# A change to a kernel

A Trainium2 kernel in Tile. Each change is traced through the code before it is run; then its result is given, and at the end why.

## The inputs

From the reference program:

~~~python
D_MODEL = 1024
BATCH = 1
SEQ = 256
DEPTH = 1
GRID_W = 64
CTX_LEN = 256
N_DIR = 2
CONV_K = 5
CHUNK = 64
EPS = 1e-6
FFN_RES = 0.5
D_FF = 2816
GDN_HEADS = 8
GDN_DK = 128
GDN_DV = 128
GDN_QK = GDN_HEADS * GDN_DK
GDN_V = GDN_HEADS * GDN_DV
MB_INNER = 2 * D_MODEL
MB_HEADDIM = 64
MB_HEADS = MB_INNER // MB_HEADDIM
MB_GROUPS = 2
MB_HPG = MB_HEADS // MB_GROUPS
MB_STATE = 128
MB_XBC = MB_INNER + 2 * MB_GROUPS * MB_STATE
IN_SIZES = (2 * GDN_QK + GDN_V, GDN_V, N_DIR * GDN_HEADS, N_DIR * GDN_HEADS, MB_INNER, MB_XBC, N_DIR * MB_HEADS, 2 * D_MODEL)
D_IN = 2 * GDN_QK + 2 * GDN_V + 2 * N_DIR * GDN_HEADS + MB_INNER + MB_XBC + N_DIR * MB_HEADS + 2 * D_MODEL
kernel_name = "hybrid_gdn_ssd_macaron_prefix"
_first_inputs = setup_inputs
_narrow_inputs = setup_inputs
~~~

The reference program's inputs, by name, type and shape:

~~~text
x: float32 [1, 256, 1024]
c: float32 [1, 1024]
ctx: float32 [1, 256, 1024]
c_ctx: float32 [1024]
w_ada: float32 [1, 1024, 9216]
b_ada: float32 [1, 9216]
norm_g: float32 [1, 3, 1024]
ffn_w_gu: float32 [1, 2, 1024, 5632]
ffn_w_down: float32 [1, 2, 2816, 1024]
w_in: float32 [1, 1024, 10848]
gdn_conv_w: float32 [1, 5, 3072]
gdn_A_log: float32 [1, 2, 8]
gdn_dt_bias: float32 [1, 2, 8]
gdn_norm_g: float32 [1, 128]
mb_conv_w: float32 [1, 5, 2560]
mb_conv_b: float32 [1, 2560]
mb_A_log: float32 [1, 2, 32]
mb_dt_bias: float32 [1, 2, 32]
mb_D: float32 [1, 32]
mb_norm_g: float32 [1, 2048]
w_branch_gdn: float32 [1, 1024, 1024]
w_branch_mb: float32 [1, 2048, 1024]
w_out: float32 [1, 1024, 1024]
final_g: float32 [1024]
~~~

## The kernel

This version passes the check below. Parts that the changes do not touch are left out, as marked.

~~~python
from contextlib import ExitStack
import concourse.bass as bass
import concourse.tile as tile
from concourse import mybir
F32 = mybir.dt.float32
F32R = mybir.dt.float32r
AF = mybir.ActivationFunctionType
ALU = mybir.AluOpType
AX = mybir.AxisListType
PSUM = bass.MemoryType.PSUM
DRAM = bass.MemoryType.DRAM
P = 128
D = 1024
KD = 8
NL = 256
NT = 512
FF = 2816
MF = 22
EPS = 1e-6
TF = (2, 3, 0, 1)
TB = (3, 2, 1, 0)
S4 = 16
BANKS = dict(mm=2, tr=1, ch=2, sd=1, mg=2)
NRAW, NHI, NLO = 4, 3, 3
TAGS = dict(tA=4, tS=3, tL=2, tM=2, tZ=2)
T4 = 2
NCV = 2
POOLC = lambda t, s: False
PLAN = """10/k3 block_decay k6 5/elim 18/g5 13/dts 20/v2 g10 v7 13/m0 14/m1 13/chain_start s0 s1 m2 m3 22/q9
    B_part 27/x17 25/lat_h 22/C_part 30/zB5 g17 zA9 chain_out 13/s2 s3 14/gdn_norm 15/ssd_pre h40 51/y0 gdn_out y1 70/mb_out"""
NG = 5
GQ = 0
SSE = "gvg"
EST = ("t4", "tt")
OFA = 0
WPR = 3
OSQ, YAL = "c4", "gggg"
F2A = ("ch", "sd")
F2T, W2L, HUT = ["mm", "mm", "mg", "mg", "tr", "ch"], "dve", "tZ"
CBT, S0T, XCT = "n8", "ring", "kt"
WAT = [("tt", "tt"), ("tt", "tt"), ("c4", "c4"), ("ring", "ring"), ("s4", "s4"), ("s4", "s4"), ("tt", "tt"), ("c4", "c4")]
DGA, DGB, DGM = "g", "av", "v"
PYD = ("sd", "tr")
XDT = "c4"
YOT = 'tA'
XWT = 'tS'
SSX = "vvvv"
SSY = "vv"
ZK = ()
ZV = 9
L2T = ('ch', 'tr')
GRT = ('c4', 'tt')
BG = (3, 0, 3)
WLO = ("dve", "dve")
TC_KW = dict(schedule_with_timeline_sim=True)
CHUNKS = ((8, 8, 6), (6, 6, 6, 4))
PASSES = (((0, 8), (8, 8), (16, 2), (18, 4)), ((0, 6), (6, 6), (12, 6), (18, 4)))
SQE = "gvgv"
NF = 3
LDA = 4
VL = XL = QL = ("dve",)
BL = ("dve",)
WOK = 0
WO0 = 0
MB4 = False
PSS = ("ch",)
PYO = ("mg", "ch")
L2A = (4,)
L2R = 2
WSP = ()
SQS = ("aaaa", "gaga")
KLO = ("dve", "dve")
KSP = 4
NB = (1, 3, 5, 7)
KCV = ("tt", 4)
PGT = ("sd",)
L2B = ("tr",)
KL = ("dve",)
MDE = 'vg'
BDE = "vg"
ADA_PE = [(0, 1), (2, 0)]
ADA_G = [(k, 1) for k in range(8)]
def body(tc, I, out, dbg=None):
    nc = tc.nc
    with ExitStack() as ctx:
        Kernel(tc, ctx, I, out, dbg).run()
class Ks:
    def __init__(self, kern, nk, n, name, dt=F32R, lazy=False, tag="s4"):
        w = min(nk, 1024 // n)
        self.new = lambda: (kern.s4 if tag == "s4" else kern.tt)([P, w, n], name, dt)
        self.t = [None if lazy else self.new() for _ in range(-(-nk // w))]
        self.w = w
    def __getitem__(self, k):
        if self.t[k // self.w] is None:
            self.t[k // self.w] = self.new()
        return self.t[k // self.w][:, k % self.w]
class Packed:
    def __init__(self, t):
        self.t = t
    def __getitem__(self, k):
        j = k // 2
        return self.t[j // 2 * 2][:, k % 2, NL * (j % 2):NL * (j % 2) + NL]
class Ring:
    def __init__(self, kern, nslots, name, tag="s4"):
        if tag == "s4":
            t = [kern.s4([P, 2, 512], f"{name}{i}") for i in range(nslots)]
        else:
            t = [kern.tp.tile([P, 2, 512], F32, tag=tag, bufs=nslots, name=f"{name}{i}") for i in range(nslots)]
        self.b = [x[:, j] for x in t for j in range(2)]
        self.i = 0
    def __call__(self, shape=None):
        a = self.b[self.i % len(self.b)]
        self.i += 1
        if shape is None:
            return a
        if len(shape) == 2:
            return a[:, 0:shape[1]]
        return a[:, 0:shape[1] * shape[2]].rearrange("p (a b) -> p a b", a=shape[1])
class Kernel:
    def __init__(self, tc, ctx, I, out, dbg):
        self.tc, self.nc, self.I, self.out = tc, tc.nc, I, out
        self.dbg = dbg or (lambda name, ap: None)
        pool = lambda name, bufs=1, **kw: ctx.enter_context(tc.tile_pool(name=name, bufs=bufs, **kw))
        self.cp = pool("const")
        self.wp = pool("wts")
        self.sp = pool("data")
        self.tp = pool("tmp")
        self.pm = pool("psm", space=PSUM)
        self.ps = pool("pss", space=PSUM)
        self.dp = pool("scr", space=DRAM)
        self.wprio = 2000000
        self.na = 0
        self.nst = 0
    def const(self, shape, name, dt=F32):
        return self.cp.tile(shape, dt, name=name)
    def load_const(self, name, shape, bcast=False):
        t = self.const(shape, name)
        src = self.I[name]
        self.nc.sync.dma_start(t, src.to_broadcast(shape) if bcast else src)
        return t
    def s4(self, shape, name, dt=F32):
        return self.sp.tile(shape, dt, tag="s4", bufs=S4, name=name)
    def prio(self, p):
        self.tc.cur_priority = 1000000 * p
    def t4(self, shape, name, dt=F32, bufs=3):
        return self.tp.tile(shape, dt, tag="t4", bufs=T4, name=name)
    def t2(self, shape, name, dt=F32, tag="tA"):
        return self.tp.tile(shape, dt, tag=tag, bufs=TAGS[tag], name=name)
    def mmp(self, shape=(P, 512), name="acc"):
        return self.pm.tile(list(shape), F32, tag="mm", bufs=BANKS["mm"], name=name)
    def mm4(self, i, shape=(P, 512), name="acc"):
        return self.mmp(shape, name) if i % 4 < 2 else self.smp(shape, name, "mg")
    def smp(self, shape=(P, 512), name="psx", tag="tr"):
        return self.ps.tile(list(shape), F32, tag=tag, bufs=BANKS[tag], name=name)
    def unit(self, src, eng="dve", ahead=True, slots=None):
        nc = self.nc
        n = src.shape[-1]
        keep, self.tc.cur_priority = self.tc.cur_priority, self.wprio if ahead else self.tc.cur_priority
        raw = self.raw([P, n], "raw")
        (nc.gpsimd if eng == "pool" and GQ else nc.sync).dma_start(raw, src)
        if slots:
            hi, lo = slots([P, n], "whk", F32R), slots([P, n], "wlk", F32R)
        else:
            hi = self.wp.tile([P, n], F32R, tag="whi", bufs=NHI, name="whi")
            lo = self.wp.tile([P, n], F32R, tag="wlo", bufs=NLO, name="wlo")
        nc.scalar.copy(hi, raw)
        w = n // (2 if eng in WSP or eng == "both" else 1)
        engs = dict(pool=[nc.gpsimd], dve=[nc.vector], both=[nc.gpsimd, nc.vector])[eng]
        for i, c in enumerate(range(0, n, w)):
            engs[i % len(engs)].tensor_tensor(lo[:, c:c + w], raw[:, c:c + w], hi[:, c:c + w].bitcast(F32), op=ALU.subtract)
        if ahead:
            self.wprio = self.tc.cur_priority
            self.tc.cur_priority = keep
        return hi, lo
    def raw(self, shape, name):
        return self.wp.tile(shape, F32, tag="raw", bufs=NRAW, name=name)
    def mm3(self, acc, wh, wl, xh, xl, start, stop):
        mm = self.nc.tensor.matmul
        mm(acc, wh, xh, start=start, stop=False)
        mm(acc, wh, xl, start=False, stop=False)
        mm(acc, wl, xh, start=False, stop=stop)
    def run(self):
        self.prio(1)
        self.setup()
        h = self.norm_h(0, NT, self.ada_first())
        self.ffn(0, h, NT, self.ada_rest())
        self.hF = self.const([P, KD, NL], "hF")
        self.mixer(self.norm_h(1, NT))
        self.ffn(1, None, NL, None)
        self.final()
    def setup(self):
        nc, I = self.nc, self.I
        cr = [self.t4([1, D], "crow") for _ in range(2)]
        for i in range(2):
            nc.scalar.dma_start(cr[i], I["crow"][:, i])
        spk = self.const([P, 112], "spk")
        nc.scalar.dma_start(spk, I["spk"])
        cT = spk[:, 0:16].rearrange("p (k s) -> p k s", s=2)
        self.norm_g = spk[:, 16:40].rearrange("p (i k) -> p i k", k=KD)
        self.b_ada = spk[:, 40:112]
        self.x = [Ks(self, KD, NL, "xl", F32), Ks(self, KD, NL, "xc", F32)]
        for i, n in enumerate(("xl", "xc")):
            for j in range(2):
                nc.sync.dma_start(self.x[i].t[j], I[n][:, 4 * j:4 * j + 4])
        ones = self.ones = self.const([P, P], "ones")
        nc.vector.memset(ones, 1.0)
        self.mhalf = self.const([P, 1], "mhalf")
        nc.vector.memset(self.mhalf, -0.5)
        self.cTs = self.const([P, KD, 2], "cTs")
        nc.scalar.activation(self.cTs, cT, AF.Silu)
        self.cs = [self.kt([P, D], "cs") for _ in range(2)]
        for i in range(2):
            for j in range(2):
                pc = self.mm4(2 * i + j)
                nc.tensor.matmul(pc, ones[0:1], cr[i][:, 512 * j:512 * j + 512], start=True, stop=True)
                nc.scalar.activation(self.cs[i][:, 512 * j:512 * j + 512], pc, AF.Silu)
        self.junk = self.t4([P, D], "junk")
        def tri(name, op, sign):
            t = self.const([P, P], name)
            nc.gpsimd.affine_select(out=t, in_=ones, pattern=[[-sign, P]], base=0, channel_multiplier=sign,
                                    compare_op=op, fill=0.0)
            return t
        self.ident = tri("ident", ALU.is_equal, 1)
        self.UT = tri("UT", ALU.is_ge, -1)
        self.LT = tri("LT", ALU.is_ge, 1)
        self.ada = [self.const([P, 72], "ada_l"), self.const([P, 40], "ada_c")]
    def ada_col(self, w, s, out, pool=False):
        if pool:
            pr = self.t4([P, D], "adap")
            self.nc.gpsimd.tensor_tensor(pr, w, self.cs[s], op=ALU.mult)
            self.nc.scalar.activation(pr, pr, AF.Copy, accum_out=out)
            return
        self.nc.vector.tensor_tensor_reduce(
            out=self.junk, in0=w, in1=self.cs[s], scale=1.0, scalar=0.0,
            op0=ALU.mult, op1=ALU.add, accum_out=out)
    def ada_first(self):
        nc, V = self.nc, self.nc.vector
        ad = self.const([P, KD, 2, 2], "ada0")
        sc = self.const([P, KD, 2], "sc0")
        pa = self.smp([P, KD, 2, 2], "pada", "ch")
        loads = []
        base = self.tc.cur_priority
        def load():
            k = len(loads)
            if k < KD:
                loads.append([self.tp.tile([P, 2, 512], F32, tag="ring", bufs=3, name="wada").rearrange("p a b -> p (a b)")
                              if t == "ring" else getattr(self, t)([P, D], "wada") for t in WAT[k]])
                keep, self.tc.cur_priority = self.tc.cur_priority, base + 100000 * k
                for c in range(2):
                    nc.sync.dma_start(loads[k][c], self.I["wada01"][k, c])
                self.tc.cur_priority = keep
        for k in range(LDA):
            load()
        for k in range(KD):
            w = loads[k]
            self.tc.cur_priority = base + 100000 * k + 100
            for c in range(2):
                if (k, c) in ADA_PE:
                    for q in range(KD):
                        nc.tensor.matmul(pa[:, k, c], w[c][:, q * P:q * P + P], self.cTs[:, q], start=q == 0, stop=q == KD - 1)
            for c in range(2):
                a = ad[:, k, c]
                b = self.b_ada[:, 8 * c + k:8 * c + k + 1].to_broadcast([P, 2])
                if (k, c) in ADA_PE:
                    V.tensor_tensor(a, pa[:, k, c], b, op=ALU.add)
                    continue
                self.ada_col(w[c], 0, a[:, 0:1])
                if (k, c) in ADA_G:
                    self.ada_col(w[c], 1, a[:, 1:2], True)
                else:
                    self.ada_col(w[c], 1, a[:, 1:2])
                V.tensor_tensor(a, a, b, op=ALU.add)
            V.scalar_tensor_tensor(out=sc[:, k], in0=ad[:, k, 1], scalar=1.0,
                                   in1=self.norm_g[:, 0, k:k + 1].to_broadcast([P, 2]), op0=ALU.add, op1=ALU.mult)
            load()
            self.tc.cur_priority = base + 100000 * k + 1000
            yield sc[:, k], ad[:, k, 0]
    def ada_rest(self):
        nc = self.nc
        def gen():
            for t in range(16, 72):
                w = self.raw([P, D], "wadat")
                nc.sync.dma_start(w, self.I["wadaT"][t - 16])
                for s in range(2 if t < 40 else 1):
                    self.ada_col(w, s, self.ada[s][:, t:t + 1], POOLC(t, s))
                if t in (23, 39, 47, 71):
                    lo = {23: 16, 39: 24, 47: 40, 71: 48}[t]
                    for s in range(2 if t < 40 else 1):
                        a = self.ada[s][:, lo:t + 1]
                        nc.vector.tensor_tensor(a, a, self.b_ada[:, lo:t + 1], op=ALU.add)
                yield
        return gen()
    def rsqrt(self, out, in_, scale, eps):
        self.nc.vector.tensor_scalar(out=out, in0=in_, scalar1=scale, scalar2=eps, op0=ALU.mult, op1=ALU.add)
        mh = self.mhalf
        if len(out.shape) == 3:
            mh = mh.rearrange("p (a o) -> p a o", o=1)
        self.nc.gpsimd.tensor_tensor(out, out, mh.to_broadcast(list(out.shape)), op=ALU.pow)
    def rstd_rows(self, streams, name, tag="sd"):
        nc = self.nc
        nt = 2 * len(streams)
        nst = self.nst
        ps = self.smp([P, nt], "pss", "sd")
        parts = []
        for i, s in enumerate(streams):
            a = self.t2([P, 2, NL], "sqa")
            b = self.t2([P, 2, NL], "sqb")
            if nt == 4:
                for j in range(4):
                    xj = self.x[s].t[j // 2][:, 2 * (j % 2):2 * (j % 2) + 2]
                    q = a if j == 0 else b
                    if SQS[i][j] == "a":
                        nc.scalar.activation(q, xj, AF.Square)
                    else:
                        nc.gpsimd.tensor_tensor(q, xj, xj, op=ALU.mult)
                    if j:
                        nc.vector.tensor_tensor(a, a, q, op=ALU.add)
                    if 0 < j < 3:
                        b = self.t2([P, 2, NL], "sqb", tag=("tM", "tZ", "tS", "tS")[2 * i + j - 1])
                nc.vector.tensor_tensor(a[:, 0], a[:, 0], a[:, 1], op=ALU.add)
                sums = (a[:, 0],)
            else:
                for k in range(KD):
                    q = a[:, 0] if k == 0 else b[:, k % 2]
                    nc.scalar.activation(q, self.x[s][k], AF.Square)
                    if 0 < k < KD - 1:
                        (nc.gpsimd if SQE[nst] == "g" else nc.vector).tensor_tensor(a[:, 0], a[:, 0], q, op=ALU.add)
                sums = (a[:, 0], q)
            self.nst += nt == 2
            nst = self.nst
            parts += [(q[:, t * P:t * P + P], 2 * i + t) for q in sums for t in range(2)]
        for i, (q, t) in enumerate(parts):
            nc.tensor.matmul(ps[:, t:t + 1], q, self.ones[:, 0:1], start=i == 0, stop=i == len(parts) - 1)
        r = self.const([P, nt], name)
        self.rsqrt(r, ps, 1.0 / D, EPS)
        pr = self.smp([P, nt * P], "psr", tag)
        for t in range(nt):
            nc.tensor.matmul(pr[:, t * P:t * P + P], r[:, t:t + 1].to_broadcast([P, P]), self.ident, start=True, stop=True)
        return pr
    def mod_cols(self, i, n):
        ns = n // NL
        sc = self.const([P, KD, ns], f"sc{i}")
        sh = self.const([P, KD, ns], f"sh{i}")
        self.sh2 = sh
        for s in range(ns):
            a = self.ada[s]
            self.nc.vector.scalar_tensor_tensor(out=sc[:, :, s], in0=a[:, 24 * i + 8:24 * i + 16], scalar=1.0,
                                                in1=self.norm_g[:, i], op0=ALU.add, op1=ALU.mult)
            self.nc.vector.tensor_copy(sh[:, :, s], a[:, 24 * i:24 * i + 8])
        for k in range(KD):
            yield sc[:, k], sh[:, k]
    def norm_h(self, i, n, mods=None):
        nc = self.nc
        hH = Ks(self, KD, n, f"hH{i}", F32R, True)
        hL = Ks(self, KD, n, f"hL{i}", F32R, True)
        if i == 1:
            groups = [((s,), self.rstd_rows((s,), f"rstd{i}{s}", "ch")) for s in (1, 0)]
        else:
            ss = (0, 1) if n == NT else (0,)
            groups = [(ss, self.rstd_rows(ss, f"rstd{i}"))]
        if i == 2:
            rrow = self.t2([P, NL], "rrow", tag="tL")
            nc.scalar.copy(rrow, groups[0][1])
            yield rrow
            mods = self.mods2
        mods = list(self.mod_cols(i, n)) if mods is None else mods
        for ss, r in groups:
            g0 = NL * ss[0]
            g1 = g0 + NL * len(ss)
            for k, (sc, sh) in enumerate(mods):
                t = self.t2([P, g1 - g0], "ht")
                for s in ss:
                    a, b = NL * s, NL * s + NL
                    u = t[:, a - g0:b - g0]
                    nc.vector.scalar_tensor_tensor(out=u, in0=self.x[s][k], scalar=sc[:, s:s + 1],
                                                   in1=r[:, a - g0:b - g0], op0=ALU.mult, op1=ALU.mult)
                    nc.scalar.activation(hH[k][:, a:b], u, AF.Identity, bias=sh[:, s:s + 1])
                    if i == 1 and s == 0:
                        nc.scalar.activation(self.hF[:, k], u, AF.Identity, bias=sh[:, s:s + 1])
                    nc.vector.scalar_tensor_tensor(out=hL[k][:, a:b], in0=u, scalar=sh[:, s:s + 1],
                                                   in1=hH[k].bitcast(F32)[:, a:b], op0=ALU.add, op1=ALU.subtract)
                yield hH, hL, k, slice(g0, g1)
    def scaled_h(self):
        nc = self.nc
        mods = self.mods2 = list(self.mod_cols(2, NL))
        sh = self.sh2
        N1 = NL + 2
        H = [self.s4([P, 3, N1], f"xH{j}", F32R) for j in range(3)]
        L = [self.s4([P, 3, N1], f"xL{j}", F32R) for j in range(3)]
        for j in range(3):
            n = min(3, KD - 3 * j)
            src = sh[:, 3 * j:3 * j + n, 0:1].to_broadcast([P, n, 2])
            nc.scalar.copy(H[j][:, 0:n, NL:N1], src)
            nc.vector.tensor_tensor(L[j][:, 0:n, NL:N1], src, H[j].bitcast(F32)[:, 0:n, NL:N1], op=ALU.subtract)
        for k, (sc, _) in enumerate(mods):
            h, l = H[k // 3][:, k % 3], L[k // 3][:, k % 3]
            nc.scalar.activation(h[:, 0:NL], self.x[0][k], AF.Copy, scale=sc[:, 0:1])
            nc.vector.scalar_tensor_tensor(out=l[:, 0:NL], in0=self.x[0][k], scalar=sc[:, 0:1],
                                           in1=h.bitcast(F32)[:, 0:NL], op0=ALU.mult, op1=ALU.subtract)
            yield h, l, k
    def all_h(self, gen):
        for hH, hL, k, cols in gen:
            pass
        return hH, hL
    def normed(self, acc):
        u = self.t2([P, NL], "hu", tag=HUT)
        b = self.t2([P, 1], "hb", tag=HUT)
        self.nc.vector.tensor_tensor(u, acc[:, 0:NL], self.rrow, op=ALU.mult)
        self.nc.scalar.copy(b, acc[:, NL:NL + 1])
        return u, b
    def ffn(self, i, hg_, n, bg):
        nc, I = self.nc, self.I
        wgu, wdn = I[f"wgu{i}"], I[f"wdn{i}"]
        streams = [(0, 0, NL)] + ([(1, NL, NT)] if n == NT else [])
        gcol = 16 if i == 0 else 64
        hg = []
# ... lines 417 to 419 left out
        if nf:
            tags = ["mm", "mm", "mg", "mg", "tr", "ch"] if i == 0 else F2T
            w = n + 2 * i
            first = [self.mmp([P, w]) if t == "mm" else self.smp([P, w], "acc", t) for t in tags[:nf]]
# ... lines 424 to 441 left out
        spare = list(F2A)
        for ch in CHUNKS[i]:
            aH, aL = Ks(self, ch, n, "aH"), Ks(self, ch, n, "aL", tag="tt")
            for m in range(ch):
                if first:
                    acc, first = first[0:2], first[2:]
# ... lines 448 to 474 left out
            if m0 == 0:
                for s, a, b in streams:
                    g = self.const([P, KD], f"hg{i}{s}")
                    nc.vector.tensor_scalar(out=g, in0=self.ada[s][:, gcol:gcol + 8], scalar1=0.5, scalar2=None,
                                            op0=ALU.mult)
                    hg.append(g)
            for k0, nk in ((k0, nk) for k0, nk in PASSES[i] if m0 <= k0 < m0 + ch):
                units = {}
                for grp in ([(1,), (0,)] if i == 0 and k0 + nk == MF else [tuple(range(len(streams)))]):
                    g0, g1 = NL * grp[0], NL * grp[-1] + NL
                    for t in range(8 * nk):
# ... lines 486 to 498 left out
                        if k == nk - 1:
                            for s in grp:
                                xs = self.x[s][m]
                                nc.vector.scalar_tensor_tensor(out=xs, in0=acc[:, NL * s - g0:NL * s - g0 + NL], scalar=hg[s][:, m:m + 1],
                                                               in1=xs, op0=ALU.mult, op1=ALU.add)
            m0 += ch
        if bg is not None:
            for _ in bg:
                pass
    def final(self):
        nc = self.nc
        fg = self.fg
        r = self.rstd_rows((0,), "rstdf")
        for k in range(KD):
            nc.scalar.activation(self.x[0][k], self.x[0][k], AF.Copy, scale=fg[:, k:k + 1])
        for j in range(4):
            y = self.t2([P, 2, NL], "y")
            nc.vector.tensor_tensor(y, self.x[0].t[j // 2][:, 2 * (j % 2):2 * (j % 2) + 2],
                                    r.rearrange("p (o n) -> p o n", o=1).to_broadcast([P, 2, NL]), op=ALU.mult)
            (nc.sync, nc.scalar)[j % 2].dma_start(self.out[:, 2 * j:2 * j + 2], y)
    def proj(self, name, u, hH, hL, n, lo="dve"):
        wh, wl = self.unit(self.I[name][u], lo)
        acc = self.mmp([P, n])
        for k in range(KD):
            sl = slice(k * P, k * P + P)
            self.mm3(acc, wh[:, sl], wl[:, sl], hH[k][:, 0:n], hL[k][:, 0:n], k == 0, k == KD - 1)
        return acc
    def whole(self, src):
        keep, self.tc.cur_priority = self.tc.cur_priority, self.wprio
        raw = self.raw([P, src.shape[-1]], "raw")
        self.nc.sync.dma_start(raw, src)
        self.wprio = self.tc.cur_priority
        self.tc.cur_priority = keep
        return raw
    def projf(self, name, u):
        w = self.whole(self.I[name][u])
        acc = self.mmp([P, NL])
        for k in range(KD):
            self.nc.tensor.matmul(acc, w[:, k * P:k * P + P], self.hF[:, k], start=k == 0, stop=k == KD - 1)
        return acc
    def conv_silu(self, acc, n, cw, outt=None, bias=None, cv=None):
        nc = self.nc
        R = n // 64
        cv = cv or self.cv
        buf = self.cbuf[self.ncb % len(self.cbuf)]
        self.ncb += 1
        a3 = acc.rearrange("p (r c) -> p r c", c=64)
        nc.scalar.copy(buf[:, 0:R, 2:66], a3)
        if R == 8:
            nc.scalar.copy(buf[:, 5:8, 0:2], a3[:, 4:7, 62:64])
            nc.scalar.copy(buf[:, 4:7, 66:68], a3[:, 5:8, 0:2])
        u = cv([P, n])
        u3 = u.rearrange("p (r c) -> p r c", c=64)
# ... lines 552 to 560 left out
    def mixer(self, hg):
        nc, I = self.nc, self.I
        wu = [self.abd_unit()] + [self.unit(I["wk"][h], KLO[h], slots=(self.c4, self.t4)[h]) for h in range(2)]
        accs = [self.mmp([96, NT]), self.mmp(), self.smp(name="acc", tag="mg")]
        late = []
        for hH, hL, k, cols in hg:
            for i, ((wh, wl), a) in enumerate(zip(wu, accs)):
# ... lines 568 to 572 left out
                else:
                    self.mm3(*arg)
        for _, _, arg in sorted(late, key=lambda x: x[:2]):
            self.mm3(*arg)
        self.hH, self.hL = hH, hL
        self.xsd = self.dp.tile([P, KD, NL], F32, name="xsd")
# ... lines 579 to 584 left out
        self.cv = Ring(self, NCV, "cv")
        take = lambda g, n=1: [next(g, None) for _ in range(n)]
        zB, zA, g, k = self.zB_gen(), self.zA_gen(), self.g_gen(), self.keys(accs[1:])
        G = dict(k=k, g=g, zB=zB, zA=zA, v=self.values(), x=self.xs_gen(), q=self.q_gen(), h=self.ssd_all())
        T = {}
# ... lines 590 to 609 left out
    def mix_setup(self):
        nc, V = self.nc, self.nc.vector
        self.ncb = self.ne = 0
        self.cbuf = [self.const([P, 8, 68], f"cbuf{i}") for i in range(2)]
        for b in self.cbuf:
            nc.gpsimd.memset(b, 0.0)
        cp = self.t2([P, 265], "cpk")
        nc.sync.dma_start(cp, self.I["cpk"])
        cc = self.const([P, 265], "cc")
        V.tensor_scalar(out=cc[:, 0:241], in0=cp[:, 0:241], scalar1=0.5, scalar2=None, op0=ALU.mult)
# ... lines 620 to 628 left out
        dt = lambda shape, name: self.dp.tile(shape, F32, name=name)
# ... lines 630 to 640 left out
    def abd_unit(self):
        nc = self.nc
        keep, self.tc.cur_priority = self.tc.cur_priority, self.wprio
        raw = self.raw([P, KD * 96], "rawabd")
        nc.sync.dma_start(raw, self.I["wabd"])
        wh = self.wp.tile([P, KD * 96], F32R, tag="whi", bufs=NHI, name="whabd")
        nc.scalar.copy(wh, raw)
        wl = self.wp.tile([P, KD * 96], F32R, tag="wlo", bufs=NLO, name="wlabd")
        nc.vector.tensor_tensor(wl, raw, wh.bitcast(F32), op=ALU.subtract)
        self.wprio = self.tc.cur_priority
        self.tc.cur_priority = keep
        return wh, wl
    def softplus(self, sp, e, z2, x):
        nc, V = self.nc, self.nc.vector
        V.tensor_scalar(out=e, in0=x, scalar1=-1.0, scalar2=None, op0=ALU.mult)
        V.tensor_tensor(e, e, x, op=ALU.min)
        nc.scalar.activation(e, e, AF.Exp)
        V.tensor_scalar(out=sp, in0=e, scalar1=2.0, scalar2=None, op0=ALU.add)
        V.reciprocal(sp, sp)
        V.tensor_tensor(e, e, sp, op=ALU.mult)
        V.tensor_tensor(z2, e, e, op=ALU.mult)
        V.tensor_scalar(out=sp, in0=z2, scalar1=1.0 / 17, scalar2=None, op0=ALU.mult)
        for q in (15, 13, 11, 9, 7, 5, 3):
            V.scalar_tensor_tensor(out=sp, in0=sp, scalar=1.0 / q, in1=z2, op0=ALU.add, op1=ALU.mult)
        V.scalar_tensor_tensor(out=sp, in0=sp, scalar=1.0, in1=e, op0=ALU.add, op1=ALU.mult)
        V.tensor_scalar(out=x, in0=x, scalar1=0.0, scalar2=None, op0=ALU.max)
        V.scalar_tensor_tensor(out=sp, in0=sp, scalar=2.0, in1=x, op0=ALU.mult, op1=ALU.add)
    def abdt(self, acc):
        nc, V, I = self.nc, self.nc.vector, self.I
        C = self.const
        mm = nc.tensor.matmul
        ct = self.t2([96, NT], "abdc", tag="tM")
        nc.scalar.copy(ct, acc)
        pab = self.smp([P, 4, 96], "pab", "sd")
        for t in range(4):
            nc.tensor.transpose(pab[:, t], ct[:, t * P:t * P + P], self.ident[0:96, 0:96])
# ... lines 677 to 685 left out
        V.tensor_scalar(out=alog, in0=alog, scalar1=-1.0, scalar2=None, op0=ALU.mult)
        gb = self.t2([P, 64], "gb", tag="tM")
        sel = [self.t2([P, 16, 4, 2], f"sel{i}", tag="tL") for i in range(2)]
        for q in sel:
            nc.gpsimd.memset(q, 0.0)
        halves = slice(0, 64), slice(64, P)
        gc = gb.rearrange("p (t u) -> p t u", t=4)
# ... lines 693 to 699 left out
        V.tensor_scalar(out=bt, in0=bt, scalar1=1.0, scalar2=None, op0=ALU.add)
        V.reciprocal(bt, bt)
        V.tensor_scalar(out=nbt, in0=bt, scalar1=-1.0, scalar2=None, op0=ALU.mult)
# ... lines 703 to 709 left out
        for hb, hs in enumerate(halves):
            V.tensor_copy(sel[0][hs, :, :, hb], pc[hs, 0].rearrange("p t u -> p u t"))
        pr = self.smp([P, 3, P], "prow", "mg")
        nc.tensor.transpose(pr[0:64, 0], gb, self.ident)
        for i, q in enumerate(sel):
            q = q.rearrange("p u t b -> p (u t b)")
            nc.tensor.transpose(pr[:, 1 + i], q, self.ident)
        rows = self.t2([64, P], "rows", tag="tM")
        nc.scalar.copy(rows, pr[0:64, 0])
        nc.scalar.dma_start(self.gsd, rows)
        self.gn, self.nb = C([P, 64], "gn"), C([P, 64], "nb")
        for i, q in ((1, self.gn), (2, self.nb)):
            V.tensor_reduce(out=q, in_=pr[:, i].rearrange("p (b c) -> p c b", b=2), op=ALU.add, axis=AX.X)
        V.tensor_scalar(out=self.gn[64:P], in0=self.gn[64:P], scalar1=-1.0, scalar2=None, op0=ALU.mult)
        self.gcA = C([P, 4, 16], "gcA")
# ... lines 725 to 727 left out
        V.tensor_scalar(out=ngc, in0=gc, scalar1=-1.0, scalar2=None, op0=ALU.mult)
        neg = self.neg = C([P, 4, 16], "neg")
        nc.scalar.activation(neg, gc, AF.Exp)
        V.tensor_scalar(out=neg, in0=neg, scalar1=-1.0, scalar2=None, op0=ALU.mult)
# ... lines 732 to 737 left out
    def dts(self):
        nc, V = self.nc, self.nc.vector
        C = self.const
        mm = nc.tensor.matmul
        x = self.t2([P, 4, 64], "dtx", tag="tZ")
        e = self.t2([P, 4, 64], "dte", tag="tZ")
        z2 = self.t2([P, 4, 64], "dtz", tag="tL")
        V.tensor_copy(x, self.xdt)
        dt = self.dt = self.xdt
        self.softplus(dt, e, z2, x)
        g = self.t2([P, 4, 64], "dtg", tag="tL")
        V.tensor_tensor(g, dt, self.alog[:, 16:80].rearrange("p (o c) -> p o c", o=1).to_broadcast([P, 4, 64]), op=ALU.mult)
        pc = self.smp([P, 2, 4, 64], "pcd", "mg")
# ... lines 751 to 756 left out
        V.tensor_copy(gt, pc[:, 1])
        pr = self.smp([P, P], "prow", "mg")
        nc.tensor.transpose(pr, gc[:, 0:2].rearrange("p t c -> p (t c)"), self.ident)
        rw = self.t2([P, P], "rows_a", tag="tL")
        nc.scalar.activation(rw, pr, AF.Copy, scale=-1.0)
        nc.scalar.dma_start(self.asd, rw)
    def l2(self, src, n, dst, scale, eps, tags=("tr", "tr"), buf=None):
        nc, V = self.nc, self.nc.vector
# ... lines 765 to 769 left out
        r = self.tp.tile([P, nt], F32, tag="l2r", bufs=L2R, name="l2r")
        if nt in L2A:
            for t in range(nt):
                nc.scalar.activation(sq[:, t], pv[:, t], AF.Square, accum_out=r[:, t:t + 1])
        else:
            nc.scalar.activation(sq, pv, AF.Square)
# ... lines 776 to 780 left out
        for t in range(nt):
            nc.tensor.transpose(pb[:, t * P:t * P + P], tok[:, t], self.ident)
        nc.scalar.copy(dst, pb)
        return tok
    def keys(self, accs):
        nc = self.nc
        N = self.N = self.n8([P, 2, 32, 32], "N")
        cv = Ring(self, KCV[1], "kcv", KCV[0])
        kb = Ring(self, 3, "kb", "ring")
        for h in range(8):
            acc = accs[h] if h < len(accs) else self.proj("wk", h, self.hH, self.hL, NT, KL[h % len(KL)])
            s = self.conv_silu(acc, NT, self.cwg[:, 8 + h], cv=cv)
            kT = self.t2([P, NT], "kT", tag="tS")
            tok = self.l2(s, NT, kT, 1.0, EPS, ("ch", L2B[h % len(L2B)]), kb)
            nc.scalar.dma_start(self.kTsc[:, :, h].rearrange("t p c -> p t c"), kT.rearrange("p (t c) -> p t c", t=4))
            nc.scalar.dma_start(self.ksc[:, :, h].rearrange("t p c -> p t c"), tok)
# ... lines 797 to 800 left out
            G = kb([P, 4, P])
            nc.scalar.copy(G, pg)
            nc.sync.dma_start(self.Gsd[h, :, 0:P].rearrange("t r c -> r t c"), G)
            if h in NB:
# ... lines 805 to 810 left out
    def block_decay(self):
        nc, G = self.nc, self.nc.gpsimd
        gn, nb = self.gn, self.nb
        BS, BM = (nc.vector if c == "v" else G for c in BDE)
        self.D = []
        for sb in range(2):
            D = self.c4([P, 32, 32], "D")
            row, col = self.bc(gn[:, 32 * sb:32 * sb + 32], 32, 32), self.rep(gn[:, 32 * sb:32 * sb + 32], 32)
            BS.tensor_tensor(D, row, col, op=ALU.subtract)
            G.affine_select(out=D, in_=D, pattern=[[1, 32], [-1, 32]], base=0, channel_multiplier=0,
                            compare_op=ALU.is_gt, fill=-1e30)
            nc.scalar.activation(D, D, AF.Exp)
            BM.tensor_tensor(D, D, self.bc(nb[:, 32 * sb:32 * sb + 32], 32, 32), op=ALU.mult)
            self.D.append(D)
    def decay(self, t, d):
# ... lines 826 to 829 left out
        E = self.c4([P, 8, P], "E")
        s = -1 if d == 0 else 1
        nc.gpsimd.affine_select(out=E, in_=gr, pattern=[[0, 8], [-s, P]], base=0, channel_multiplier=s,
                                compare_op=ALU.is_ge, fill=-1e30)
        for h in range(8):
# ... lines 835 to 837 left out
    def tt(self, shape, name, dt=F32):
        return self.tp.tile(shape, dt, tag="tt", bufs=4, name=name)
    def kt(self, shape, name):
        return self.tp.tile(shape, F32, tag="kt", bufs=2, name=name)
    def c4(self, shape, name, dt=F32):
        return self.tp.tile(shape, dt, tag="c4", bufs=2, name=name)
    @staticmethod
    def bc(ap, n, w):
        return ap.rearrange("p (h o) -> p h o", o=1).to_broadcast([ap.shape[0], n, w])
    @staticmethod
    def rep(ap, n):
        return ap.rearrange("p (o c) -> p o c", o=1).to_broadcast([ap.shape[0], n, ap.shape[1]])
    def n8(self, shape, name):
        return self.sp.tile(shape, F32, tag="n8", bufs=1, name=name)
    def elim(self):
        nc, V, N = self.nc, self.nc.vector, self.N
# ... lines 854 to 865 left out
    def tok_major(self, s, dst, name):
        nc = self.nc
        pv = self.smp([P, 4, P], "ptm")
        for t in range(4):
            nc.tensor.transpose(pv[:, t], s[:, t * P:t * P + P], self.ident)
        xt = self.t2([P, 4, P], name)
        nc.scalar.copy(xt, pv)
        nc.scalar.dma_start(dst, xt)
    def values(self):
        for h in range(8):
            acc = self.proj("wv", h, self.hH, self.hL, NT, VL[h % len(VL)])
            s = self.conv_silu(acc, NT, self.cwg[:, 16 + h])
            self.tok_major(s, self.vsc[:, :, h].rearrange("t p c -> p t c"), "vt")
            yield
    def lat_h(self):
        nc = self.nc
        for i, X in enumerate((self.hH, self.hL)):
            for j in (0, 2):
                dst, src = X.t[j][:, :, NL:NT], X.t[j + 1].bitcast(F32)[:, :, 0:NL]
                if i:
                    nc.vector.tensor_copy(dst, src)
                else:
                    nc.scalar.copy(dst, src)
        self.hH, self.hL = Packed(self.hH.t), Packed(self.hL.t)
    def q_gen(self):
        qT = self.qT = Ks(self, 8, NL, "qT", F32)
        for h in range(8):
            acc = self.proj("wq", h, self.hH, self.hL, NL, QL[h % len(QL)])
            s = self.conv_silu(acc, NL, self.cwg[:, h])
            self.l2(s, NL, qT[h], 128.0, 128.0 * EPS)
            yield
    def xs_gen(self):
        for m in range(16):
            acc = self.proj("wxs", m, self.hH, self.hL, NT, XL[m % len(XL)])
            s = self.conv_silu(acc, NT, self.cwm[:, m], None, self.cbias[:, m:m + 1])
            self.tok_major(s, self.xsc[:, :, m * P:m * P + P].rearrange("t p c -> p t c"), "xst")
            yield
    def B_part(self):
        nc = self.nc
        BT = self.BT = self.s4([P, 2, NT], "BT")
        BC = self.s4([P, 1024], "BC")
        self.CT = BC[:, 0:512].rearrange("p (g n) -> p g n", g=2)
        Btok = self.Btok = BC[:, 512:1024].rearrange("p (t g n) -> p t g n", t=2, g=2)
        for gi in range(2):
            acc = self.proj("wBC", gi, self.hH, self.hL, NT)
            self.conv_silu(acc, NT, self.cwm[:, 16 + gi], BT[:, gi], self.cbias[:, 16 + gi:17 + gi])
            pv = self.smp([P, 2, P], "pB")
            for t in range(2):
                nc.tensor.transpose(pv[:, t], BT[:, gi, NL + t * P:NL + t * P + P], self.ident)
            nc.scalar.copy(Btok[:, :, gi], pv)
    def C_part(self):
        for gi in range(2):
            acc = self.projf("wBC", 2 + gi)
            self.conv_silu(acc, NL, self.cwm[:, 18 + gi], self.CT[:, gi], self.cbias[:, 18 + gi:19 + gi])
    def zB_gen(self):
        nc, V = self.nc, self.nc.vector
# ... lines 922 to 937 left out
    def zA_gen(self):
        nc, V = self.nc, self.nc.vector
        for m in range(8):
            acc = self.projf("wzA", m)
            th = self.t2([P, NL], "zth", tag="tZ")
            nc.scalar.activation(th, acc, AF.Tanh, scale=0.5)
            V.scalar_tensor_tensor(out=th, in0=th, scalar=1.0, in1=acc, op0=ALU.add, op1=ALU.mult)
            nc.scalar.dma_start(self.zAsc[m], th)
            yield
    def g_gen(self):
        for m in range(16):
            acc = self.projf("wg", m)
            th = self.t2([P, NL], "gth", tag="tZ")
            self.nc.scalar.activation(th, acc, AF.Tanh, scale=0.5)
            self.nc.scalar.dma_start(self.gsc[m], th)
            yield
    def merge(self, s):
        nc, V = self.nc, self.nc.vector
        tiles = (TF[s], TB[s])
# ... lines 957 to 959 left out
        TT = [self.tt([P, 8, P], f"TT{d}") for d in range(2)]
        TD = self.t2([P, 8, 64], "TD", tag="tM")
# ... lines 962 to 966 left out
        Lm = self.tp.tile([P, 16, 96], F32, tag="lm", bufs=1, name="Lm")
        L21, L10 = Lm[:, :, 0:64], Lm[:, :, 64:96]
        RA, RB = self.t4([P, 16, 64], "RA"), self.t2([P, 16, 32], "RB", tag="tL")
        q4 = [slice(32 * i, 32 * i + 32) for i in range(4)]
        c2 = [slice(0, 32), slice(32, 64)]
        part = lambda d, q: TD[q4[q], :, c2[q % 2]] if d == 0 else TT[1][q4[q], :, q4[q]]
        for d in range(2):
            t = tiles[d]
# ... lines 975 to 985 left out
        MS, MM = (V if c == "v" else nc.gpsimd for c in MDE)
# ... lines 987 to 1009 left out
        for q in (0, 2):
            nc.scalar.copy(B1[q4[q]], pw[q4[q]])
        for q in (0, 2):
            for d in range(2):
                for h in range(8):
                    mm(px[q4[q + 1], d, h], B1[q4[q], d, h], part(d, q)[:, h], start=True, stop=True)
        for q in (0, 2):
            nc.scalar.copy(TD[q4[q + 1], :, c2[0]], px[q4[q + 1], 0])
            V.tensor_copy(TT[1][q4[q + 1], :, q4[q]], px[q4[q + 1], 1])
        t0, t1 = tiles
# ... lines 1020 to 1025 left out
        Z = Lm[:, :, 0:64].rearrange("p (d h) c -> p d h c", d=2)
# ... lines 1027 to 1033 left out
        for h in range(8):
            mm(pb[lo, h], L21[hi, 8 + h], Wt[:, h], start=True, stop=True)
        nc.scalar.copy(Z[lo, 0], pf[lo])
        nc.scalar.copy(Z[lo, 1], pb[lo])
        pf, pb = (self.smp([P, 8, 64], f"pTu{d}", "mg") for d in range(2))
        for h in range(8):
# ... lines 1040 to 1042 left out
        V.tensor_tensor(TT[0][lo, :, hi], pf[lo], bc(nbt[lo, t0, 0:8], 8, 64), op=ALU.mult)
        nc.scalar.activation(TT[1][hi, :, lo], pb[hi], AF.Copy, scale=-1.0)
        return TT
    def chain_start(self):
        self.ch = Ring(self, 3, "ch", "ring")
        self.S = self.n8([P, 16, P], "S")
    def chain_out(self):
        self.o = [self.s4([P, 8, P], f"o{t}") for t in range(2)]
        for t in range(2):
            self.nc.gpsimd.memset(self.o[t], 0.0)
    def chain_step(self, s, TT):
        nc, V = self.nc, self.nc.vector
        ch, S, bc = self.ch, self.S, self.bc
        lat = s >= 2
        for d in range(2):
# ... lines 1058 to 1062 left out
            if lat:
                QK, Qi = self.decay(t, d)
                for q in range(2):
                    hq = slice(4 * q, 4 * q + 4)
                    pq = self.smp([P, 4, P], "pq", "ch")
                    for j in range(4):
                        h = 4 * q + j
# ... lines 1070 to 1072 left out
                for j in range(2):
                    hs = slice(4 * j, 4 * j + 4)
                    nc.gpsimd.tensor_tensor(Qi[:, hs], Qi[:, hs], self.qT.t[j][:, :, ts], op=ALU.mult)
            hqs = [slice(4 * q, 4 * q + 4) for q in range(2)]
            vt = [ch([P, 4, P]) for _ in range(2)]
            for q in range(2):
                nc.sync.dma_start(vt[q], self.vsc[t, :, hqs[q]])
            if s < 3:
                kt = [ch([P, 4, P]) for _ in range(2)]
                for q in range(2):
                    nc.sync.dma_start(kt[q], self.ksc[t, :, hqs[q]])
            if s > 0:
                pp = [self.smp([P, 4, P], "pP", "ch") for _ in range(2)]
                for q in range(2):
                    u0 = 8 * d + 4 * q
# ... lines 1088 to 1093 left out
            for q in range(2):
                us = slice(8 * d + 4 * q, 8 * d + 4 * q + 4)
                pn = self.smp([P, 4, P], "pn", "ch")
                for j in range(4):
                    nc.tensor.matmul(pn[:, j], TT[d][:, 4 * q + j], vt[q][:, j], start=True, stop=True)
                if s < 3:
                    V.tensor_tensor(vt[q], pn, bc(self.wk[:, t, us], 4, P), op=ALU.mult)
                if lat:
                    vn.append(ch([P, 4, P]))
                    if d == 0:
                        nc.scalar.copy(vn[q], pn)
                    else:
                        V.tensor_tensor(vn[q], pn, bc(self.bt[:, t, us], 4, P), op=ALU.mult)
            if lat:
                for q in range(2):
                    po = self.smp([P, 4, P], "po", "ch")
                    for j in range(4):
                        h = 4 * q + j
                        nc.tensor.matmul(po[:, j], Qi[:, h], S[:, 8 * d + h], start=True, stop=False)
                        nc.tensor.matmul(po[:, j], QK[:, h], vn[q][:, j], start=False, stop=True)
                    oo = self.o[t][:, hqs[q]]
                    if s == 2:
                        nc.scalar.copy(oo, po)
                    else:
                        V.tensor_tensor(oo, po, oo, op=ALU.add)
            if s < 3:
                for q in range(2):
                    u0 = 8 * d + 4 * q
                    pS = self.smp([P, 4, P], "pS", "ch")
                    for j in range(4):
                        nc.tensor.matmul(pS[:, j], kt[q][:, j], vt[q][:, j], start=True, stop=True)
                    if s == 0:
                        nc.scalar.copy(S[:, u0:u0 + 4], pS)
                    else:
                        for j in range(4):
                            V.scalar_tensor_tensor(out=S[:, u0 + j], in0=S[:, u0 + j], scalar=self.egt[:, t, u0 + j:u0 + j + 1],
                                                   in1=pS[:, j], op0=ALU.mult, op1=ALU.add)
    def gdn_norm(self):
        nc, V = self.nc, self.nc.vector
        o, bc = self.o, self.bc
        rs = self.const([P, 2, 8], "ors")
        for t in range(2):
            sq = getattr(self, OSQ)([P, 8, P], "osq")
            nc.scalar.activation(sq, o[t], AF.Square)
            V.tensor_reduce(out=rs[:, t], in_=sq, op=ALU.add, axis=AX.X)
        self.rsqrt(rs, rs, 1.0 / 128, EPS)
        for t in range(2):
            V.tensor_tensor(o[t], o[t], bc(rs[:, t], 8, P), op=ALU.mult)
    def gdn_out(self):
        nc, V = self.nc, self.nc.vector
# ... lines 1144 to 1146 left out
        for h2 in range(4):
            pv = self.smp([P, 2, NL], "pya", "ch")
            for j in range(2):
                for t in range(2):
# ... lines 1151 to 1164 left out
    def ssd_pre(self):
        nc, V = self.nc, self.nc.vector
# ... lines 1167 to 1199 left out
        BT, CT = self.BT, self.CT
# ... lines 1201 to 1210 left out
    def ssd_off(self, gi, hf):
        nc, V, G = self.nc, self.nc.vector, self.nc.gpsimd
# ... lines 1213 to 1215 left out
        EW, ED, EO = (V if c == "v" else G for c in SSE)
        xg = getattr(self, XCT)([P, 2, 512], "xct")
        nc.sync.dma_start(xg, self.xsc[2:4, :, x0:x0 + 512].rearrange("t p c -> p t c"))
        if S0T == "ring":
            S0 = self.tp.tile([P, 2, 512], F32, tag="ring", bufs=3, name="S0")
        elif S0T == "lm":
            S0 = self.tp.tile([P, 16, 96], F32, tag="lm", bufs=1, name="S0").rearrange("p a b -> p (a b)")[:, 0:1024]
# ... lines 1223 to 1257 left out
    def ssd_diag(self, gi, hf, t):
        nc, V, G = self.nc, self.nc.vector, self.nc.gpsimd
# ... lines 1260 to 1264 left out
        E = []
# ... lines 1266 to 1270 left out
        A, B = E
# ... lines 1272 to 1296 left out
        py = self.smp([P, 8, 64], "pyd", PYD[t])
# ... lines 1298 to 1300 left out
    def ssd_gate(self, gi, hf):
        nc, V = self.nc, self.nc.vector
        y, xl = self.yx[gi, hf]
        for t in range(2):
            zt = self.t2([P, 512], "zt", tag="tL")
            nc.sync.dma_start(zt, self.zsc[t, 2 * gi + hf])
            V.tensor_tensor(y[:, t], y[:, t], zt, op=ALU.mult)
            nc.scalar.activation(zt, y[:, t], AF.Square, accum_out=self.rsum[:, t, gi, hf:hf + 1])
    def ssd_norm(self, gi):
        V = self.nc.vector
        r = self.const([P, 2], f"yr{gi}")
        V.tensor_tensor(r, self.rsum[:, :, gi, 0], self.rsum[:, :, gi, 1], op=ALU.add)
        self.rsqrt(r, r, 1.0 / 1024, 4 * EPS)
        for hf in range(2):
            y = self.yx[gi, hf][0]
            for t in range(2):
                V.tensor_scalar(out=y[:, t], in0=y[:, t], scalar1=r[:, t:t + 1], scalar2=None, op0=ALU.mult)
# ... lines 1318 to 1337 left out
        nc, V = self.nc, self.nc.vector
# ... lines 1339 to 1354 left out
        nc, V, I = self.nc, self.nc.vector, self.I
# ... lines 1356 to 1374 left out
        V.tensor_scalar(out=gm, in0=self.ada[0][:, 40:48], scalar1=0.5, scalar2=None, op0=ALU.mult)
# ... lines 1376 to 1392 left out
def _tiles(w, pairs):
    import numpy as np
    K, M = w.shape
    t = w.reshape(K // 128, 128, M // 128, 128)
    n = len(pairs) // 8
    o = np.empty((n, 128, 8, 128), w.dtype)
    for i, (m, k) in enumerate(pairs):
        o[i // 8, :, i % 8] = t[k, :, m]
    return o.reshape(n, 128, 1024)
def layout(inp):
    import numpy as np
    A = {}
# ... lines 1405 to 1450 left out
def kernel(**inputs):
# ... lines 1452 to 1456 left out
    I = {n: nc.dram_tensor("in_" + n, a.shape, mybir.dt.from_np(a.dtype), kind="ExternalInput").ap()
         for n, a in arrays.items()}
    out = nc.dram_tensor("out_0", (128, 8, 256), F32, kind="ExternalOutput").ap()
# ... lines 1460 to 1465 left out
~~~

## The check

Each version is built for the chip and then run in the instruction-level simulator with its race detector on. The run must end, and the outputs must be finite and agree with the reference within bounds. A version can fail by a data race, a semaphore race, a deadlock, NaN or inf, wrong values, a read of memory that it has not written, or a refusal by the build. The simulator fills memory that was never written with NaN and refuses most reads of bytes that still belong to an earlier tile. Tile gives a tile its slot at its first write; tiles of one tag take their slots in the order in which the code first writes them, while other ready work may be reordered; a deadlock over slots is found when the kernel is built.

## Change 1, to the kernel above

~~~diff
--- before.py
+++ after.py
@@ -25,7 +25,6 @@
 TAGS = dict(tA=4, tS=3, tL=2, tM=2, tZ=2)
 T4 = 2
 NCV = 2
-POOLC = lambda t, s: False
 PLAN = """10/k3 block_decay k6 5/elim 18/g5 13/dts 20/v2 g10 v7 13/m0 14/m1 13/chain_start s0 s1 m2 m3 22/q9
     B_part 27/x17 25/lat_h 22/C_part 30/zB5 g17 zA9 chain_out 13/s2 s3 14/gdn_norm 15/ssd_pre h40 51/y0 gdn_out y1 70/mb_out"""
 NG = 5
@@ -78,8 +77,7 @@
 KL = ("dve",)
 MDE = 'vg'
 BDE = "vg"
-ADA_PE = [(0, 1), (2, 0)]
-ADA_G = [(k, 1) for k in range(8)]
+ADA_PE = [(k, c) for k in range(8) for c in range(2) if c or k < 4]
 def body(tc, I, out, dbg=None):
     nc = tc.nc
     with ExitStack() as ctx:
@@ -224,12 +222,7 @@
         self.UT = tri("UT", ALU.is_ge, -1)
         self.LT = tri("LT", ALU.is_ge, 1)
         self.ada = [self.const([P, 72], "ada_l"), self.const([P, 40], "ada_c")]
-    def ada_col(self, w, s, out, pool=False):
-        if pool:
-            pr = self.t4([P, D], "adap")
-            self.nc.gpsimd.tensor_tensor(pr, w, self.cs[s], op=ALU.mult)
-            self.nc.scalar.activation(pr, pr, AF.Copy, accum_out=out)
-            return
+    def ada_col(self, w, s, out):
         self.nc.vector.tensor_tensor_reduce(
             out=self.junk, in0=w, in1=self.cs[s], scale=1.0, scalar=0.0,
             op0=ALU.mult, op1=ALU.add, accum_out=out)
@@ -237,7 +230,6 @@
         nc, V = self.nc, self.nc.vector
         ad = self.const([P, KD, 2, 2], "ada0")
         sc = self.const([P, KD, 2], "sc0")
-        pa = self.smp([P, KD, 2, 2], "pada", "ch")
         loads = []
         base = self.tc.cur_priority
         def load():
@@ -253,22 +245,20 @@
             load()
         for k in range(KD):
             w = loads[k]
-            self.tc.cur_priority = base + 100000 * k + 100
+            self.tc.cur_priority = base + 100000 * (k - 1) + 100
+            pa = self.smp([P, 2, 2], "pada", ("ch", "sd")[k % 2])
             for c in range(2):
                 if (k, c) in ADA_PE:
                     for q in range(KD):
-                        nc.tensor.matmul(pa[:, k, c], w[c][:, q * P:q * P + P], self.cTs[:, q], start=q == 0, stop=q == KD - 1)
+                        nc.tensor.matmul(pa[:, c], w[c][:, q * P:q * P + P], self.cTs[:, q], start=q == 0, stop=q == KD - 1)
             for c in range(2):
                 a = ad[:, k, c]
                 b = self.b_ada[:, 8 * c + k:8 * c + k + 1].to_broadcast([P, 2])
                 if (k, c) in ADA_PE:
-                    V.tensor_tensor(a, pa[:, k, c], b, op=ALU.add)
+                    V.tensor_tensor(a, pa[:, c], b, op=ALU.add)
                     continue
                 self.ada_col(w[c], 0, a[:, 0:1])
-                if (k, c) in ADA_G:
-                    self.ada_col(w[c], 1, a[:, 1:2], True)
-                else:
-                    self.ada_col(w[c], 1, a[:, 1:2])
+                self.ada_col(w[c], 1, a[:, 1:2])
                 V.tensor_tensor(a, a, b, op=ALU.add)
             V.scalar_tensor_tensor(out=sc[:, k], in0=ad[:, k, 1], scalar=1.0,
                                    in1=self.norm_g[:, 0, k:k + 1].to_broadcast([P, 2]), op0=ALU.add, op1=ALU.mult)
@@ -282,7 +272,7 @@
                 w = self.raw([P, D], "wadat")
                 nc.sync.dma_start(w, self.I["wadaT"][t - 16])
                 for s in range(2 if t < 40 else 1):
-                    self.ada_col(w, s, self.ada[s][:, t:t + 1], POOLC(t, s))
+                    self.ada_col(w, s, self.ada[s][:, t:t + 1])
                 if t in (23, 39, 47, 71):
                     lo = {23: 16, 39: 24, 47: 40, 71: 48}[t]
                     for s in range(2 if t < 40 else 1):
@@ -365,6 +355,10 @@
             mods = self.mods2
         mods = list(self.mod_cols(i, n)) if mods is None else mods
         for ss, r in groups:
+            if i == 0:
+                row = self.t2([P, NT], "rrow0", tag="tL")
+                nc.scalar.copy(row, r)
+                r = row
             g0 = NL * ss[0]
             g1 = g0 + NL * len(ss)
             for k, (sc, sh) in enumerate(mods):
~~~

### Trace

1. The diff in order.
 - `POOLC` goes.
 - `ADA_PE` becomes 12 pairs: c=1 for all k, c=0 for k<4. `ADA_G` goes.
 - `ada_col` loses its pool branch, and with it the `t4` tile "adap".
 - `pa` changes from one `[P, KD, 2, 2]` PSUM tile of tag `ch` to one `[P, 2, 2]` tile per k, tag `ch` for even k and `sd` for odd k.
 - Compute for k moves to priority `base + 100000 * (k - 1) + 100`.
 - `ada_rest` drops the fourth argument.
 - `norm_h` with i == 0 copies `r` into "rrow0", `[P, NT]`, tag `tL`.

2. Names. Does anything printed still use `POOLC`, `ADA_G` or the pool argument? `ada_first` and `ada_rest` are the only printed callers, and both are edited. `layout` is partly left out. It must prepare `wada01[k, c]` differently for the two paths: a matmul wants input rows on partitions, while `ada_col` wants output rows there. The passing code already mixes both forms in one array. Whether `layout` selects by `ADA_PE` is in unprinted lines, so no fault can rest on it.

3. Coverage of `ad`. For k=0..3 both c are on TensorE, with `V.tensor_tensor(a, pa[:, c], b)` writing both columns. For k=4..7, c=0 gets `a[:, 0:1]` and `a[:, 1:2]` from two `ada_col` calls, then the bias; c=1 comes from `pa[:, 1]`. At k=7, `pa[:, 0]` is never written and never read. All 32 entries per partition are written before `sc[:, k]` and the yield.

4. Operands. `w[c][:, q * P:q * P + P]` is 128×128 and `self.cTs[:, q]` is `[P, 2]`, both F32 in SBUF. The output `pa[:, c]` is `[P, 2]` F32 in PSUM. For k=3 the weight is a ring tile viewed as `[P, 1024]`, and q=7 ends at column 1024. The add has one PSUM input and one SBUF input, output in SBUF. These are legal on their engines.

5. Accumulation bits. Can the c=1 group damage c=0 in one bank? The code emits eight matmuls for c=0 with `start=q == 0`, then eight for c=1. The Trainium skill's PSUM page states that a first matmul clears bits of the whole bank but not data, and only a later non-first matmul of an open group suffers. Group c=0 is closed by then. Could the two groups interleave if w[1] lands first? Same-bank TensorE instructions of one tile keep queue order under Tile's dependency tracking, so c=1 follows c=0. VectorE reads of `pa[:, 0]` stand after all the matmuls and share the tracked bank, so no PE write meets them.

6. Slots of `sd`, one bank. The order of first writes is `ps` ("pss"), `pr` ("psr"), then pa for k=1, 3, 5, 7. Does `pr` hold the bank while pa(1) needs it? Formerly `r` was `pr`, read by every `scalar_tensor_tensor` through k=7; left so, that would lock, since h for k=1 needs pa(1). Now `nc.scalar.copy(row, r)` and `r = row` stand before `enumerate(mods)` first runs the generator. The last reader of `pr` is that copy, so pa(1) takes the bank next. pa(3) waits on the bias add of k=1, pa(5) on k=3, pa(7) on k=5. None of these adds depends on a later pa.

7. Slots of `ch`, two banks. `ffn` makes six first accumulators for i == 0, the last with tag `ch`; its writes are in left-out lines. If it is written as h arrives, the order is pa(0), accumulator, pa(2), pa(4), pa(6). pa(0) takes one bank, the accumulator the other until the end of k=7. pa(0) is released by the bias adds of k=0, and pa(2) takes that freed bank; pa(4) and pa(6) repeat it. Would pa(4) be forced onto the accumulator's bank? Slots come from a free pool, so the free one serves. If the accumulator starts only after k=7, the order is easier still.

8. The row copy. `r` is `[P, 4 * 128]` = `[P, 512]`, and the row is `[P, NT]` = `[P, 512]`. Stream s=0 reads 0:256, s=1 reads 256:512. Every byte is written by one ScalarE copy before use. Tag `tL` has two slots, and "zt" `[P, 512]` already sets 2048 bytes, so nothing grows. `rstd_rows` takes `tA`, `tM`, `tZ`, `tS`; printed `tL` users of the first phase are absent, so row gets a slot at once.

9. Tag `t4`, two slots. The order is cr[0], cr[1], junk. Junk's first write moves from k=0 to k=4 if nothing in the background asks earlier. It needs a crow slot, freed by the `pc` matmuls. Removing eight "adap" tiles leaves fewer claimants.

10. Weight buffers. At k=0 both `tt` tiles are read only by the 16 matmuls, so load 6 (`tt`) gets them back without needing h. The `c4` pair of k=2 is likewise read only by TensorE, then given to load 7. Loads 4 and 5 in `s4` make 4 (x) + 8 (hH, hL) + 4 = 16 = `S4`, the same tiles in the same order as before. No cycle appears.

11. Priorities. `base` is at least 1000000, so k=0 runs near 900100: positive, merely earlier. `load()` still restores its priority. Each matmul depends on its DMA and on `cTs`; the priority alters ranking only. Putting pa(k+1) ahead of h(k) on TensorE could stall but not lock, since load k+1 does not wait on h(k).

12. Removed pool work. The GpSimd multiply and ScalarE accumulate had their own waits, which go with their tiles; VectorE now writes `a[:, 1:2]` and reads it in the bias add, tracked by Tile. `self.junk` is rewritten by successive VectorE instructions and read by none.

13. Weighing. No certain fault follows from printed lines. The riskiest new access is pa(1) on the single `sd` bank, closed by `nc.scalar.copy(row, r)` with `r = row`. What remains is the unseen selection in `layout` and the unseen `ch` accumulator in `ffn`. The forecast is that the version builds, ends and agrees with the reference.

Verdict before the run: it passes the check (chance of passing: 87 in 100).

### Result

The version passed the check. It also gave the right result on a Trainium2 chip.

## Why change 1 passed

A near version deadlocked:

~~~text
DeadlockException: Deadlock detected!
Tile pada_236 (needed by I-237, InstMatmult from kernel.py::253) is waiting for a slot of tag 'sd' of pool 'pss' (bufs=1); all of that tag's slots are held by psr_156.
Tile whi_428 (needed by I-430, InstTensorCopy from kernel.py::164) is waiting for a slot of tag 'whi' (without tag= or offset=, a tile's tag is its name) of pool 'wts' (bufs=3); all of that tag's slots are held by whi_269, whi_326, whi_381.
Tile raw_613 (needed by I-614, InstDMACopy from kernel.py::158) is waiting for a slot of tag 'raw' (without tag= or offset=, a tile's tag is its name) of pool 'wts' (bufs=4); all of that tag's slots are held by raw_426, raw_471, raw_518, raw_563.
[cut]
~~~

From that version to this one:

~~~diff
--- before.py
+++ after.py
@@ -356,4 +356,8 @@
         mods = list(self.mod_cols(i, n)) if mods is None else mods
         for ss, r in groups:
+            if i == 0:
+                row = self.t2([P, NT], "rrow0", tag="tL")
+                nc.scalar.copy(row, r)
+                r = row
             g0 = NL * ss[0]
             g1 = g0 + NL * len(ss)
~~~

The riskiest place is tag `sd`, which has one PSUM bank (`sd=1` in `BANKS`). `rstd_rows` fills it with "psr" before `enumerate(mods)` starts `ada_first`. `("ch", "sd")[k % 2]` then asks for the same bank at k=1. If `r` were still "psr", the `scalar_tensor_tensor` calls through k=7 would read it. The scale for k=1 comes from `sc[:, 1]`, which needs `pa` of k=1, and that tile could not get its slot. The lines `nc.scalar.copy(row, r)` and `r = row` come before the loop over `mods`. The copy is therefore the last reader of "psr", and the bank is freed without any k being finished.

The near version differs only by lacking these lines. Its message names the blocked wait that the cycle turns on: `pada_236`, needed by I-237, waits for tag `sd`, held by `psr_156`. The waits of `whi_428` and `raw_613` are likely knock-on effects. The deciding rule is a slot rule of Tile, taken from the message and the check's text: a tile gets a slot at its first write, and the slot is held while reads of the earlier tile remain. The later odd k each wait only for the bias add of the previous odd k. The version also gave the right result on the chip.

The trace in hindsight. The forecast was right. Step 6 decided it, and the near message confirms its cycle. Step 9 is false in "Removing eight "adap" tiles": the old `ADA_PE` held (0, 1), which left by `continue`, so seven were made. Step 12 is false in "VectorE now writes `a[:, 1:2]`" as the replacement of the pool work. All removed pool columns were c=1; they now come from matmuls into `pa[:, 1]` and the bias add, while for c=0 and k=4..7 `ada_col` on VectorE already wrote that column. Steps 2 and 7 rested on left-out lines of `layout` and `ffn`, and step 7 also on a guess about free slots. The pass settles both doubts for this version.

To carry over. When a tile made inside a generator takes a one-bank PSUM tag, check whether the bank's present holder is still read by work that depends on that new tile; a copy to SBUF before the loop frees the bank if it takes over all those reads.
